# A change to a kernel

A Trainium2 kernel in Tile for eight cores. Each change is traced through the code before it is run; then its result is given, and at the end why.

## The inputs

From the reference program:

~~~python
D_MODEL = 1024
BATCH = 1
SEQ = 256
DEPTH = 2
N_MIXERS = 2
PLE_DIM = 256
FFN_HIDDEN = ((8 * D_MODEL // 3 + 255) // 256) * 256
DA_HEADS = 8
DA_HEAD_DIM = D_MODEL // (2 * DA_HEADS)
Q_BLOCK = 128
NA_HEADS = 16
NA_HEAD_DIM = D_MODEL // NA_HEADS
GRID_W = 64
NA_KR = 8
NA_KC = 16
NORM_EPS = 1e-6
SUBLN_EPS = 1e-5
DEPTH_2 = 1
N_META = 16
D_MIX = D_MODEL
HEAD_DIM = 64
D_ATTN = D_MIX // 2
N_ATTN_HEADS = D_ATTN // HEAD_DIM
D_CONV = D_MIX - D_ATTN
N_CONV_GROUPS = D_CONV // HEAD_DIM
CONV_WIDTH = 3
D_FF = 4 * D_MODEL
EPS = 1e-5
NEG_INF = -1e30
D_IN_PROJ = 3 * D_ATTN + N_ATTN_HEADS + 3 * D_CONV
_drawn_inputs = setup_float32
def setup_float32(seed=0):
    out = dict(first_inputs(seed))
    for name, value in second_inputs(seed + 1).items():
        if name != "x":
            out[name + "_2"] = value
    return out
def setup_float32(seed=0):
    import zlib
    import numpy as np
    out = dict(_drawn_inputs(seed))
    spreads = {}
    factors = {'norm_ple': 4.416,
     'da_lambda_k1': 8.0,
     'da_lambda_q2': 8.0,
     'out_norm_g_2': 3.834,
     'norm_mlp_g_2': 3.586,
     'final_norm_g_2': 2.697}
    for name, (base, spread) in spreads.items():
        noise = np.random.default_rng([zlib.crc32(name.encode()), seed]).standard_normal(out[name].shape)
        drawn = base * np.exp(spread * noise) if base else spread * noise
        out[name] = __import__('jax').numpy.asarray(drawn.astype(out[name].dtype))
    for name, factor in factors.items():
        out[name] = (out[name] * factor).astype(out[name].dtype)
    return out
def setup_inputs():
    return {k: jnp.asarray(v).astype(jnp.bfloat16) for k, v in setup_float32(0).items()}
~~~

## The kernel

This version passes the check below. Parts that the changes do not touch are left out, as marked.

~~~python
import math
import numpy as np
import ml_dtypes
import concourse.bass as bass
import concourse.tile as tile
from concourse import mybir
F32 = mybir.dt.float32
BF = mybir.dt.bfloat16
AF = mybir.ActivationFunctionType
ALU = mybir.AluOpType
AX = mybir.AxisListType
G8 = [list(range(8))]
C8 = ("core_a", "core_b", "hbm")
BIG = 1.0e30
def input_shard_spec():
    return {
        "x": (None, C8, None),
        "p": (None, None, C8, None),
        "na_rpb": (None, C8, None, None),
        "da_w_o": (None, C8, None),
        "ffn_w_gate": (None, None, C8),
        "ffn_w_up": (None, None, C8),
# ... lines 23 to 27 left out
def _consts():
# ... lines 29 to 37 left out
    nam = np.tile(nam, (2, 4))
# ... lines 39 to 46 left out
    c = np.concatenate([ident, ident[::-1], blk, np.ones((128, 128), np.float32)], 1)
    return (dist.astype(ml_dtypes.bfloat16), np.ascontiguousarray(slopes), nam.astype(ml_dtypes.bfloat16),
            cm.astype(ml_dtypes.bfloat16), c.astype(ml_dtypes.bfloat16))
E_ = mybir.EngineType
WIN_NS = 2400
EARLY = 16
def kernel(tc, ins, outs):
    nc = tc.nc
    out = outs[0]
    dist_np, slopes_np, nam_np, cm_np, c_np = _consts()
    dist_d = nc.inline_tensor(dist_np, name="dist_c")
    slopes_d = nc.inline_tensor(slopes_np, name="slopes_c")
    nam_d = nc.inline_tensor(nam_np, name="nam_c")
# ... lines 60 to 62 left out
    with ExitStack() as es:
        W = es.enter_context(tc.sbuf_pool(name="wts", bufs=1))
        A = es.enter_context(tc.sbuf_pool(name="act", bufs=1))
        T = es.enter_context(tc.sbuf_pool(name="tmp", bufs=1))
        RX = es.enter_context(tc.sbuf_pool(name="rxp", bufs=3))
        PS = es.enter_context(tc.psum_pool(name="ps", bufs=7))
        PSW = es.enter_context(tc.psum_pool(name="psw", bufs=1))
        es.enter_context(tc.manual_schedule(engines={E_.PE, E_.Activation, E_.DVE, E_.SP}))
        V, S_, P = nc.vector, nc.scalar, nc.tensor
        def ps(shape, dt=F32):
            t = PS.tile([128, 512 if dt == F32 else 1024], dt, name="ps", tag="ps")
            n = int(np.prod(shape[1:]))
            v = t[0:shape[0], 0:n]
            if len(shape) == 3:
                v = v.rearrange("p (a b) -> p a b", a=shape[1])
            return v
        def wt(name, shape):
            if name == "wo0":
                return W.tile(shape, BF, name=name)
            if name[:2] == "wo" or name[:3] == "wpg":
                return W.tile(shape, BF, name=name, tag="wo", bufs=3)
            if name[:3] == "wpp":
                return W.tile(shape, BF, name=name, tag=name, bufs=1)
            if name in ("wqkv0", "wqkv1", "w2"):
                return W.tile(shape, BF, name=name, tag="wq", bufs=2)
            return W.tile(shape, BF, name=name)
        SYNC = mybir.DependencyInfo(mybir.DependencyClass.Sync, mybir.DependencyReason.DATA)
        issued = []
        gates, marks, latest = [], {}, [None]
        hold = []
        def ld(o, i, after=None):
            d = nc.sync.dma_start(out=o, in_=i)
            shape = [int(x) for x in o.shape]
            run = shape[-1] * 2
            t = int(np.prod(shape)) * 2 / 330.0 * min(2.0, max(1.0, 512.0 / run))
            issued.append((d, t))
            if hold:
                gates.append((d, hold.pop()))
            n, tot = len(issued) - 1, t
            while n > 0 and tot < (WIN_NS if len(issued) > EARLY else 2800) and len(issued) - n < 8:
                n -= 1
                tot += issued[n][1]
            if tot >= WIN_NS:
                tc.add_manual_dep(d.ins, issued[n][0].ins.name, SYNC, reason="load window")
            if after is not None:
                tc.add_manual_dep(d.ins, after.ins.name, SYNC, reason="behind the send")
        LNEXP = "natural_log_exp_and_others"
        gq = nc.gpsimd
        idt = A.tile([128, 128], BF, name="idt")
        gq.memset(idt[:], 0.0)
        gq.affine_select(out=idt[:], in_=idt[:], compare_op=ALU.not_equal, fill=1.0, base=0, pattern=[[-1, 128]], channel_multiplier=1)
        ident = idt[:]
        x_sb = A.tile([32, 1024], BF, name="x_sb")
        ld(x_sb[:], ins["x"][0])
        g1 = A.tile([16, 128], BF, name="g1")
        S_.dma_start(out=g1[:], in_=ins["norm_mix"][:, :].rearrange("l (k p) -> (l k) p", p=128))
        S_.preload_act_table_set(LNEXP)
        dist = A.tile([128, 2, 256], BF, name="dist")
        S_.dma_start(out=dist[:], in_=dist_d[:, :, :])
        pid = nc.sync.partition_id()
        pidg = gq.partition_id()
        wz = A.tile([128, 512], BF, name="wz")
        V.memset(wz[:], 0.0)
        tri = A.tile([128, 272], BF, name="tri")
        gq.memset(tri[:], 8.0)
        gq.affine_select(out=tri[:], in_=tri[:], compare_op=ALU.is_ge, fill=0.0, base=0, pattern=[[1, 272]], channel_multiplier=-1)
        ones_t = A.tile([128, 128], BF, name="ones_t")
        V.memset(ones_t[:], 1.0)
        ones = ones_t[:]
        one32 = A.tile([1, 1], F32, name="one32")
        V.memset(one32[:], 1.0)
        gA = A.tile([5, 128], BF, name="gA")
        V.memset(gA[:], 0.0)
        gB = A.tile([32, 128], BF, name="gB")
        gC = A.tile([39, 128], BF, name="gC")
        V.memset(gC[:], 0.0)
        eps6 = A.tile([128, 1], F32, name="eps6")
        gq.memset(eps6[:], 1e-6)
        eps5 = A.tile([128, 1], F32, name="eps5")
        gq.memset(eps5[:], 1e-5)
        ones32 = A.tile([64, 128], F32, name="ones32")
        gq.memset(ones32[:], 1.0)
        eps56 = A.tile([128, 1], F32, name="eps56")
        gq.memset(eps56[:], 1e-11)
        for i, n in enumerate(["da_lambda_q1", "da_lambda_k1", "da_lambda_q2", "da_lambda_k2"]):
            gq.dma_start(out=gA[1 + i:2 + i, 0:64], in_=ins[n][0:1, :])
        gq.dma_start(out=gA[0:1, :], in_=ins["da_subln"][0:1, :])
        csb = A.tile([128, 256], BF, name="csb")
        rident, blk = csb[:, 0:128], csb[:, 128:256]
        slope = A.tile([128, 1], F32, name="slope")
        bff = A.tile([128, 1], F32, name="bff")
        bfb = A.tile([128, 1], BF, name="bfb")
        bqb = A.tile([128, 128], BF, name="bqb")
        p_sb = A.tile([32, 2, 256], BF, name="p_sb")
        meta_sb = A.tile([16, 1024], BF, name="meta_sb")
        nam = A.tile([128, 256], BF, name="nam")
        cm = A.tile([128, 2, 272], BF, name="cm")
        nabf = A.tile([128, 2, 6, 64], BF, name="nabf")
        wqkv, wo, wg, wu, wd, wpg, wpp = [], [], [], [], [], [], []
        def rows(t, s, n, p0=0, p1=128):
            for i in range(n):
                ld(t[p0:p1, i, 0:512], s[:, i, 0:512])
                ld(t[p0:p1, i, 512:1024], s[:, i, 512:1024])
        def qkv_part(t, src, i, n, after=None):
            sv = src[0, :, bass.ds(pid * 128 + 1024 * i, 128)].rearrange("(k p) c -> p k c", p=128)
            for j in range(8 // n):
                ld(t[:, n * j:n * j + n, 128 * i:128 * i + 128], sv[:, n * j:n * j + n, :], after)
        def load_o(l, src):
            n = 1 if l == 0 else 8
            t = wt(f"wo{l}", [128, n, 1024])
            rows(t, src[0].rearrange("(k p) c -> p k c", p=128), n)
            wo.append(t)
        def load_ffn(l):
            load_gu(l)
            load_wd(l)
            load_wpp(l)
        def load_gu(l):
            for lst, nm, src in ((wg, "wg", ins["ffn_w_gate"]), (wu, "wu", ins["ffn_w_up"])):
                t = wt(f"{nm}{l}", [128, 8, 352])
                sv = src[l].rearrange("(k p) c -> p k c", p=128)
                for j in range(4):
                    ld(t[:, 2 * j:2 * j + 2, :], sv[:, 2 * j:2 * j + 2, :])
                lst.append(t)
        def load_wd(l):
            t = wt(f"wd{l}", [128, 3, 1024])
            for k in range(3):
                n = 128 if k < 2 else 96
                for j in range(2):
                    ld(t[0:n, k, 512 * j:512 * j + 512], ins["ffn_w_down"][l, 128 * k:128 * k + n, 512 * j:512 * j + 512])
            wd.append(t)
        def load_wpp(l):
            t = wt(f"wpp{l}", [128, 2, 1024])
            rows(t, ins["ple_w_proj"][l].rearrange("(k p) c -> p k c", p=128), 2)
            wpp.append(t)
        def load_ple(l):
            t = wt(f"wpg{l}", [128, 8, 1024])
            rows(t, ins["ple_w_gate"][l].rearrange("(k p) c -> p k c", p=128), 8)
            wpg.append(t)
        wps = PSW.tile([128, 512], F32, name="wps")
        def warm(n, dep=None, w=256):
            r = wz[:] if dep is None else dep
            for _ in range(n):
                P.matmul(wps[:, 0:w], wz[:, 0:128], r[:, 0:w], start=True, stop=True)
        GN = {}
        def gains(src, n, nm):
            pt = ps([128, n], BF)
            P.transpose(pt, src, ident[0:n, 0:n])
            t = A.tile([128, n], F32, name=nm)
            V.tensor_copy(t[:], pt)
            return t
        def gbc(n, w, j=None):
            g = GN[n] if j is None else GN[n][:, 4 * j:4 * j + 4]
            return g.unsqueeze(2).to_broadcast([128, 8 if j is None else 4, w])
        def rsqrt(shape, ss, n, eps, tag=""):
            lnv = T.tile(shape, F32, name="lnv", tag=f"lnv{shape[1]}{tag}")
            S_.activation(lnv[:], ss, AF.Ln, bias=eps[:], scale=1.0 / n)
            rs = T.tile(shape, F32, name="rs", tag=f"rs{shape[1]}{tag}", bufs=2 if shape[1] == 32 else 1)
            latest[0] = S_.activation(rs[:], lnv[:], AF.Exp, scale=-0.5)
            return rs
        def flat(t):
            return t[:].rearrange("p k t -> p (k t)")
        def square(h3, tag, dve=False, scale=1.0):
            sq = T.tile([128, 4, 32], BF, name="sq", tag=tag)
            if dve:
                V.tensor_tensor(out=sq[:], in0=h3, in1=h3, op=ALU.mult)
            else:
                S_.activation(sq[:], h3, AF.Square, scale=scale)
            return sq
        def sumsq(sqs):
            ss = ps([128, 32])
            for k in range(8):
                P.matmul(ss, ones, sqs[k // 4][:, k % 4, :], start=(k == 0), stop=(k == 7))
            return ss
        def scaled(h3, g, j, dt=BF, tag="hg"):
            hg = T.tile([128, 4, 32], dt, name="hg", tag=f"{tag}{j}", bufs=2 if tag == "hg" else 1)
            return hg, V.tensor_tensor(out=hg[:], in0=h3, in1=gbc(g, 32, j), op=ALU.mult)
        def preload():
            S_.preload_act_table_set(LNEXP)
        ncoll = [0]
        def xchg(items):
            i = ncoll[0]
            ncoll[0] += 1
            marks[i] = latest[0]
            dsts = []
            for j, (src, shape, dt, tag, kind, pat) in enumerate(items):
                if tag[:3] == "wpp":
                    dsts.append(W.tile(shape, dt, name=f"rx{i}_{j}", tag=tag, bufs=1))
                    continue
                dsts.append(RX.tile(shape, dt, name=f"rx{i}_{j}", tag=tag, bufs={"half": 4, "rs": 2, "small": 2}[tag]))
            with tc.collective(replica_groups=G8, shared_outs=[d[:] for d in dsts], sems=len(items)) as cc:
                incs = []
                for j, (src, shape, dt, tag, kind, pat) in enumerate(items):
                    incs.append(cc.remote_dma_broadcast_einops(dsts[j][:], src, remote_sem=cc.sems[j], **{kind: pat}))
                for j, inc in enumerate(incs):
                    cc.wait_inc(cc.sems[j], inc, acquire=[dsts[j][:]])
            return dsts
        def gather(hg, rs, extra=()):
            its = [(hg[j][:], [128, 4, 8, 32], BF, "half", "repeat", "R p k t -> S p k R t") for j in range(2)]
            its.append((rs[:], [128, 8, 32], F32, "rs", "repeat", "R p t -> S p R t"))
            its += list(extra)
            r = xchg(its)
            ag = [r[j][:].rearrange("p k r t -> p k (r t)") for j in range(2)]
            return [ag, r[2][:].rearrange("p r t -> p (r t)")] + r[3:]
        def mmh(acc, wsl, ag, j):
            for k in range(4):
                P.matmul(acc, wsl(4 * j + k), ag[j][:, k, :], start=(j == 0 and k == 0), stop=(j == 1 and k == 3))
        def cols_half(rhs, w, j):
            acc = ps([128, 4, 32])
            for m in range(4):
                mm = 4 * j + m
                for k in range(8):
                    P.matmul(acc[:, m, :], w[:, k, 128 * mm:128 * mm + 128], rhs[:, k, :], start=(k == 0), stop=(k == 7))
            return acc
        def residual(h, acc, name):
            hnew = A.tile([128, 4, 32], F32, name=name)
            V.tensor_tensor(out=hnew[:], in0=h, in1=acc, op=ALU.add)
            return hnew
        def rscol(rsb):
            acc = ps([128, 2])
            for tt in range(2):
                P.matmul(acc[:, tt:tt + 1], rsb[0:1, 128 * tt:128 * tt + 128], one32[:], start=True, stop=True)
            t = T.tile([128, 2], F32, name="rsc", tag="rsc")
            S_.copy(t[:], acc)
            return t
        def diag(r):
            d = T.tile([128, 128], BF, name="dg", tag="dg", bufs=4)
            V.tensor_scalar(out=d[:], in0=ident, scalar1=r, scalar2=None, op0=ALU.mult)
            return d
        def ttr(S, bias, w, mx, sc):
            ns = T.tile([128, 272], F32, name="ns", tag="ns", bufs=4)
            V.tensor_tensor_reduce(out=ns[:, 0:w], in0=S, in1=bias, op0=ALU.add, op1=ALU.min, scale=-sc, scalar=3.0e38, accum_out=mx)
            return ns
        def expo(ns, w, mx, sm=None):
            p_ = T.tile([128, 272], BF, name="p_", tag="p_", bufs=4)
            S_.activation(p_[:, 0:w], ns[:, 0:w], AF.Exp, bias=mx, scale=-1.0, **({} if sm is None else {"accum_out": sm}))
            return p_
        warm(6, None, 512)
# ... lines 300 to 324 left out
        load_ple(1)
        w2 = wt("w2", [128, 8, 385])
        w_in = ins["w_in_2"][0]
        offs = [0, 1544, 512, 2056, 2568, 1024]
        for i, o in enumerate(offs):
            ld(w2[:, :, 64 * i:64 * i + 64], w_in[:, bass.ds(pid * 64 + o, 64)].rearrange("(k p) c -> p k c", p=128))
        ld(w2[:, :, 384:385], w_in[:, bass.ds(pid + 1536, 1)].rearrange("(k p) c -> p k c", p=128))
        t = wt("wo2", [128, 8, 1024])
        for i in range(2):
            sv = ins["w_out_2"][0, 512 * i:512 * i + 512].rearrange("(k p) c -> p k c", p=64)
            for j in range(8):
                ld(t[64 * i:64 * i + 64, j, :], sv[:, j, :])
        wo.append(t)
        wf1 = wt("wf1", [128, 8, 512])
        hold.append(8)
        sv = ins["w_ff1_2"][0].rearrange("(k p) c -> p k c", p=128)
        for j in range(8):
            ld(wf1[:, j, :], sv[:, j, :])
        wf2 = wt("wf2", [128, 4, 1024])
        rows(wf2, ins["w_ff2_2"][0].rearrange("(k p) c -> p k c", p=128), 4)
        ss = sumsq(sqs)
        warm(5, flat(hg[1]), 128)
        rs = rsqrt([128, 32], ss, 1024, eps6)
        h = []
        for j in range(2):
            t = A.tile([128, 4, 32], F32, name=f"h0_{j}")
            V.tensor_copy(t[:], pt[:, 4 * j:4 * j + 4, :])
            h.append(t)
        ag, rsb = gather(hg, rs)
        def small_0(ld, pid):
            for i, n in [(0, "norm_ffn"), (1, "norm_ple")]:
# ... lines 356 to 358 left out
            ld(gC[0:8, :], ins["norm_final"][:].rearrange("(k p) -> k p", p=128))
            for i, n in enumerate(["norm_mix_g_2", "norm_mlp_g_2"]):
                ld(gC[8 + 8 * i:16 + 8 * i, :], ins[n][0].rearrange("(k p) -> k p", p=128))
            ld(gC[24:32, :], ins["final_norm_g_2"][:].rearrange("(k p) -> k p", p=128))
# ... lines 363 to 374 left out
            ld(cm[:], cm_d[:, :, :])
        small_0(lambda o, i: gq.dma_start(out=o, in_=i), pidg)
        ali = A.tile([128, 2, 256], BF, name="ali")
        V.tensor_scalar(out=ali[:], in0=dist[:], scalar1=slope[:], scalar2=None, op0=ALU.mult)
        pT = A.tile([128, 2, 2, 32], BF, name="pT")
        pp = []
        def ple_pre(l):
            pt = ps([128, 2, 32], BF)
            for k in range(2):
                P.transpose(pt[:, k, :], p_sb[:, l, 128 * k:128 * k + 128], ident[0:32, 0:32])
            V.tensor_copy(pT[:, l], pt)
            acc = ps([128, 8, 32])
            for m in range(8):
                for k in range(2):
                    P.matmul(acc[:, m, :], wpp[l][:, k, 128 * m:128 * m + 128], pT[:, l, k, :], start=(k == 0), stop=(k == 1))
            t = A.tile([128, 8, 32], BF, name=f"pp{l}")
            V.tensor_copy(t[:], acc)
            pp.append(t)
        def qk_psum(l, ag):
            w = wqkv[l]
            accs = [ps([128, 256]), ps([128, 256])]
            for j in range(2):
                for i in range(2):
                    mmh(accs[i], lambda k: w[:, k, 128 * i:128 * i + 128], ag, j)
            return accs
        def scores(q, k_):
            Ss = {}
            for i in range(2):
                for m in range(2):
                    Ss[i, m] = ps([128, 256])
                    P.matmul(Ss[i, m], q[64 * m:64 * m + 64, 128 * i:128 * i + 128], k_[64 * m:64 * m + 64, :], start=True, stop=True)
            return Ss
        def values(l, ag, rc_):
            acc = ps([128, 2, 128])
            for tt in range(2):
                for k in range(8):
                    P.matmul(acc[:, tt, :], ag[k // 4][:, k % 4, 128 * tt:128 * tt + 128], wqkv[l][:, k, 256:384], start=(k == 0), stop=(k == 7))
            v = T.tile([128, 2, 128], BF, name="v", tag="v")
            def fin():
                V.tensor_tensor(out=v[:], in0=acc, in1=rc_[:].unsqueeze(2).to_broadcast([128, 2, 128]), op=ALU.mult)
                return v
            return fin
        def attn0(ag, rsb):
            accs = qk_psum(0, ag)
            qk = []
            for i in range(2):
                sb = T.tile([128, 256], BF, name="qk", tag=f"qk{i}")
# ... lines 422 to 425 left out
            lamp32 = A.tile([64, 2], F32, name="lamp32")
            V.tensor_tensor(out=lamp32[:, 0:1], in0=gtA[0:64, 1:2], in1=gtA[0:64, 2:3], op=ALU.mult)
            V.tensor_tensor(out=lamp32[:, 1:2], in0=gtA[0:64, 3:4], in1=gtA[0:64, 4:5], op=ALU.mult)
            subg = A.tile([128, 1], F32, name="subg")
# ... lines 430 to 435 left out
            lame = A.tile([128, 2], F32, name="lame")
            S_.activation(lame[:], lps, AF.Exp)
            nlam = A.tile([128, 1], F32, name="nlam")
            mx = T.tile([128, 4], F32, name="mx", tag="mx")
            sm = T.tile([128, 4], F32, name="sm", tag="sm")
            rc = T.tile([128, 4], F32, name="rc", tag="rc")
# ... lines 442 to 449 left out
            aT = T.tile([128, 2, 2, 256], BF, name="aT", tag="aT")
            os_ = T.tile([128, 256], BF, name="os", tag="os")
            qs = [slice(0, 128), slice(128, 256)]
            def tr(i):
                V.reciprocal(rc[:, 2 * i:2 * i + 2], sm[:, 2 * i:2 * i + 2])
                d = [diag(rc[:, 2 * i:2 * i + 1])]
                nr1 = T.tile([128, 1], F32, name="nr1", tag="nr1", bufs=2)
# ... lines 457 to 469 left out
            def pv(i):
                o = ps([128, 128])
                for kt in range(2):
                    P.matmul(o, vt[0][:, kt, :], aT[:, 0, kt, qs[i]], start=(kt == 0), stop=(kt == 1))
                sq = T.tile([128, 128], BF, name="osq", tag="osq", bufs=2)
                S_.activation(sq[:], o, AF.Square)
                return o, sq
            def head_ss(sq):
                ss = ps([128, 128])
                P.matmul(ss, ones, sq[:], start=True, stop=True)
                return ss
# ... lines 481 to 486 left out
            lnv0 = T.tile([128, 128], F32, name="lnv", tag="lnv128_0")
            S_.activation(lnv0[:], ss0, AF.Ln, bias=eps5[:], scale=1.0 / 128)
            tr(1)
            rs0 = T.tile([128, 128], F32, name="rs", tag="rs128_0")
# ... lines 491 to 503 left out
        def attn1(ag, rsb):
            accs = qk_psum(1, ag)
            qk = []
            for i in range(2):
                sb = T.tile([128, 256], BF, name="qk", tag=f"qk{i}")
# ... lines 509 to 520 left out
            mx = T.tile([128, 4], F32, name="mx", tag="mx")
# ... lines 522 to 529 left out
            aT = T.tile([128, 2, 2, 256], BF, name="aT", tag="aT")
            os_ = T.tile([128, 256], BF, name="os", tag="os")
# ... lines 532 to 542 left out
            for i in range(2):
# ... lines 544 to 553 left out
                r = T.tile([128, 128], F32, name="rcp", tag=f"rs128_{i}")
                S_.activation(r[:], s, AF.Ln)
                S_.activation(r[:], r[:], AF.Exp, scale=-1.0)
                ob = T.tile([128, 128], F32, name="ob", tag=f"lnv128_{i}")
                V.tensor_tensor(out=ob[:], in0=o, in1=r[:], op=ALU.mult)
                latest[0] = V.tensor_scalar(out=os_[:, qs[i]], in0=ob[:], scalar1=gtC[:, 34:35], scalar2=None, op0=ALU.add)
            return os_
        class Norm:
            def __init__(self, g, dve=False, tag="hg", scale=1.0):
                self.scale_ = scale
                self.g, self.dve, self.hg, self.sq, self.hs, self.tag = g, dve, [], [], [], tag
            def half(self, hj):
                j = len(self.hg)
                self.hs.append(hj)
                self.hg.append(scaled(hj[:], self.g, j, tag=self.tag)[0])
                if not self.dve:
                    self.sq.append(square(hj[:], f"sq{j}", scale=self.scale_))
            def squares(self):
                if self.dve:
                    self.sq = [square(hj[:], f"sq{j}", True) for j, hj in enumerate(self.hs)]
            def scale(self, eps):
                self.squares()
                return rsqrt([128, 32], sumsq(self.sq), 1024, eps)
        def oproj_norm(h, os_, w, g, eps, name, fill=None, rows=False):
            n = Norm(g)
            hs = []
            if rows:
                total = down_rs(w, 1, [128], [os_[:]], lambda dep: (warm(8, dep, 128), warm(7)))
            else:
                (orx,) = xchg([(os_[:].rearrange("p (s t) -> p s t", s=8), [128, 8, 32], BF, "small", "rearrange", "R p S f -> S p R f")])
                warm(9, os_[:])
            for j in range(2):
                if rows:
                    acc = total(j)
                    if j == 0:
                        warm(4, os_[:])
                else:
                    acc = cols_half(orx, w, j)
                hs.append(residual(h[j][:], acc, f"{name}{j}"))
                n.half(hs[j])
            rs = n.scale(eps)
            ag, rsb = gather(n.hg, rs)
            if fill:
                fill(flat(n.hg[1]))
            else:
                warm(10, flat(n.hg[1]), 128)
            return hs, ag, rsb
        def down_rs(wdn, nk, kp, acts, fill):
            ys, accs = [], {}
            def mm(m, k):
                n = kp[k]
                P.matmul(accs[m], wdn[0:n, k, 128 * m:128 * m + 128], acts[k], start=(k == 0), stop=(k == nk - 1))
            def evac(m):
                src = accs[m].rearrange("p (s t) -> p s t", s=8)
                latest[0] = (V.tensor_copy if m % 2 == 0 else S_.copy)(ys[m // 4][:, :, m % 4, :], src)
            for j in range(2):
                ys.append(T.tile([128, 8, 4, 32], BF, name="y", tag=f"y{j}"))
# ... lines 611 to 624 left out
            fill(yw)
            def total(j):
                acc = ps([128, 4, 32])
                af = acc.rearrange("p a b -> p (a b)")
                for s in range(8):
                    P.matmul(af, ident, r[j][:, s, :], start=(s == 0), stop=(s == 7))
                return acc
            return total
        def ffn(ag, rsb, l, fill):
            kp = [128, 128, 96]
            g = [ps([kp[m], 256]) for m in range(3)]
            u = []
            def gm(m, j):
                mmh(g[m], lambda k: wg[l][:, k, 128 * m:128 * m + kp[m]], ag, j)
            for m, j in ((0, 0), (1, 0), (0, 1), (1, 1), (2, 0), (2, 1)):
                gm(m, j)
            es, acts = [], []
            def gate(m):
                e = T.tile([128, 256], F32, name="e", tag="e", bufs=3)
                V.tensor_tensor(out=e[0:kp[m]], in0=g[m], in1=rsb[0:kp[m]], op=ALU.mult)
                S_.activation(e[0:kp[m]], e[0:kp[m]], AF.Silu)
                es.append(e)
            def gate2(m):
                V.tensor_tensor(out=es[m][0:kp[m]], in0=es[m][0:kp[m]], in1=rsb[0:kp[m]], op=ALU.mult)
            gate(0)
            gate(1)
            gate2(0)
            gate(2)
            gate2(1)
            act = T.tile([128, 3, 256], BF, name="actv", tag="actv")
            for m in range(3):
                n = kp[m]
                acc = ps([n, 256])
                for j in range(2):
                    mmh(acc, lambda k: wu[l][:, k, 128 * m:128 * m + n], ag, j)
                if m == 1:
                    gate2(2)
                V.tensor_tensor(out=act[0:n, m, :], in0=es[m][0:n], in1=acc, op=ALU.mult)
                acts.append(act[0:n, m, :])
            total = down_rs(wd[l], 3, kp, acts, fill)
            if l == 0:
                preload()
            return total
        def ple(h, total, l, g, mid=None, scale=1.0):
            n = Norm(f"ple{l}")
            hs, z = [], [ps([128, 4, 32]), ps([128, 4, 32])]
            def zpass(j, mh):
                for m in range(4):
                    mm = 4 * mh + m
                    for k in range(4):
                        P.matmul(z[mh][:, m, :], wpg[l][:, 4 * j + k, 128 * mm:128 * mm + 128], n.hg[j][:, k, :],
                                 start=(j == 0 and k == 0 and m == 0), stop=(j == 1 and k == 3 and m == 3))
            accs = [total(0)]
            if mid:
                mid()
            else:
                warm(6)
            accs.append(total(1))
            for j in range(2):
                hs.append(residual(h[j][:], accs[j], f"hf{l}{j}"))
                n.half(hs[j])
            zpass(0, 0)
            zpass(0, 1)
            ss = sumsq(n.sq)
            zpass(1, 0)
            zpass(1, 1)
            warm(8, flat(n.hg[1]), 128)
            warm(7, wz)
            rs = rsqrt([128, 32], ss, 1024, eps6)
            es = []
            for j in range(2):
                zr = T.tile([128, 4, 32], F32, name="zr", tag=f"zr{j}")
                V.tensor_tensor(out=zr[:], in0=z[j], in1=rs[:].unsqueeze(1).to_broadcast([128, 4, 32]), op=ALU.mult)
                V.tensor_scalar(out=zr[:], in0=zr[:], scalar1=-80.0, scalar2=None, op0=ALU.max)
                es.append(zr)
            sg = []
            for j in range(2):
                S_.activation(es[j][:], es[j][:], AF.Exp, scale=-1.0)
                S_.activation(es[j][:], es[j][:], AF.Ln, bias=1.0)
                e = T.tile([128, 4, 32], BF, name="ple", tag=f"ple{j}")
                S_.activation(e[:], es[j][:], AF.Exp, scale=-1.0)
                sg.append(e)
            warm(1, flat(sg[0]), 128)
            warm(8)
            nn = Norm(g, scale=scale)
            out_ = []
            for j in range(2):
                V.tensor_tensor(out=sg[j][:], in0=sg[j][:], in1=pp[l][:, 4 * j:4 * j + 4, :], op=ALU.mult)
                t = A.tile([128, 4, 32], F32, name=f"hp{l}{j}")
                V.tensor_tensor(out=t[:], in0=hs[j][:], in1=sg[j][:], op=ALU.add)
                out_.append(t)
                nn.half(t)
            return out_, nn
        def fillp(l):
            def f(dep):
                warm(2, dep, 128)
                ple_pre(l)
                warm(2, dep, 128)
                warm(5)
            return f
        os_ = attn0(ag, rsb)
        nab = A.tile([128, 2, 2, 256], BF, name="nab")
        gts = []
        def fill0(dep):
            for hh in range(2):
                for i in range(2):
                    pt = ps([128, 256])
                    P.matmul(pt, rident, nabf[:, hh, 2 - 2 * i:6 - 2 * i, :].rearrange("p a b -> p (a b)"), start=True, stop=True)
                    V.scalar_tensor_tensor(out=nab[:, hh, i, :], in0=pt, scalar=8.0, in1=nam[:], op0=ALU.mult, op1=ALU.add)
            warm(6, dep, 128)
            warm(6)
        h, ag, rsb = oproj_norm(h, os_, wo[0], "ffn0", eps6, "ha0", fill0, True)
        total = ffn(ag, rsb, 0, lambda dep: warm(6))
        h, nn = ple(h, total, 0, "mix1", lambda: ple_pre(0))
        rs = nn.scale(eps6)
        ag, rsb = gather(nn.hg, rs)
        gtC = gains(gC[:], 39, "gtC")
        for i, n in enumerate(["final", "mix2", "mlp2", "final2"]):
            GN[n] = gtC[:, 8 * i:8 * i + 8]
        V.tensor_copy(bqb[:], gtC[:, 32:33].to_broadcast([128, 128]))
        gfm = A.tile([128, 8], F32, name="gfm")
        V.tensor_tensor(out=gfm[:], in0=GN["final"], in1=GN["mix2"], op=ALU.mult)
        GN["fm"] = gfm[:]
        cdg = A.tile([128, 3, 64], BF, name="cdg")
        for i in range(3):
            gq.tensor_scalar(out=cdg[64:128, i, :], in0=idt[64:128, 64:128], scalar1=gtC[64:128, 36 + i:37 + i], scalar2=None, op0=ALU.mult)
        warm(14, flat(nn.hg[1]), 128)
        os_ = attn1(ag, rsb)
        h, ag, rsb = oproj_norm(h, os_, wo[1], "ffn1", eps6, "ha1", fillp(1))
        mn = T.tile([128, 8, 16], BF, name="mn", tag="mn")
        def fill1(dep):
# ... lines 756 to 759 left out
            mh = T.tile([128, 8, 16], F32, name="mh", tag="mh")
            V.tensor_copy(mh[:], pt)
            sq = T.tile([128, 8, 16], BF, name="msq", tag="msq")
            V.tensor_tensor(out=sq[:], in0=mh[:], in1=mh[:], op=ALU.mult)
            V.tensor_tensor(out=mh[:], in0=mh[:], in1=gbc("mix2", 16), op=ALU.mult)
            ss = ps([128, 16])
            for k in range(8):
                P.matmul(ss, ones, sq[:, k, :], start=(k == 0), stop=(k == 7))
            preload()
            rsm = rsqrt([128, 16], ss, 1024, eps5)
            gq.tensor_tensor(out=mn[:], in0=mh[:], in1=rsm[:].unsqueeze(1).to_broadcast([128, 8, 16]), op=ALU.mult)
        total = ffn(ag, rsb, 1, fill1)
        h, nn = ple(h, total, 1, "fm", scale=1e-5 ** 0.5)
        hf, sqb = [], []
        for j in range(2):
            t = A.tile([128, 4, 32], F32, name=f"hfin{j}")
            V.tensor_tensor(out=t[:], in0=h[j][:], in1=gbc("final", 32, j), op=ALU.mult)
            hf.append(t)
            sqb.append(square(t[:], f"sqb{j}"))
        warm(3, flat(nn.hg[1]), 128)
        warm(3)
        ssx = ps([128, 32])
        for i, sq in enumerate(nn.sq + sqb):
            for k in range(4):
                P.matmul(ssx, ones, sq[:, k, :], start=(i == 0 and k == 0), stop=(i == 3 and k == 3))
        ss1 = sumsq(nn.sq)
        lnx = T.tile([128, 32], F32, name="lnx", tag="ln1")
        S_.activation(lnx[:], ssx, AF.Ln, bias=eps56[:], scale=1.0 / 1024)
        warm(7)
        rsx = T.tile([128, 32], F32, name="rsx", tag="rsx")
        latest[0] = S_.activation(rsx[:], lnx[:], AF.Exp, scale=-0.5)
        marks["rsx"] = latest[0]
        rs1 = rsqrt([128, 32], ss1, 1024 * 1e-5, eps6)
        ag, rsb = gather(nn.hg, rsx)
        h = []
        for j in range(2):
            t = A.tile([128, 4, 32], F32, name=f"h2_{j}")
            V.tensor_tensor(out=t[:], in0=hf[j][:], in1=rs1[:].unsqueeze(1).to_broadcast([128, 4, 32]), op=ALU.mult)
            h.append(t)
        wa = lambda k: w2[:, k, 0:128]
        wb = lambda k: w2[:, k, 128:256]
        wuu = lambda k: w2[:, k, 256:320]
        lo, hi = slice(0, 64), slice(64, 128)
        qs = [slice(0, 128), slice(128, 256)]
        kc = T.tile([128, 272], BF, name="kc", tag="kc")
        kc2 = T.tile([128, 272], F32, name="kc2", tag="fx")
        z = T.tile([128, 272], BF, name="z", tag="z")
        v2 = T.tile([128, 3, 64], BF, name="v2", tag="v2")
        accm = ps([128, 2, 16])
        for i, (w, r0) in enumerate([(wb, 0), (wuu, 64)]):
            for k in range(8):
                P.matmul(accm[r0:128, i, :], w(k), mn[:, k, :], start=(k == 0), stop=(k == 7))
        vm = ps([16, 65])
        for k in range(8):
            P.matmul(vm, mn[:, k, :], w2[:, k, 320:385], start=(k == 0), stop=(k == 7))
        lsg = [[T.tile([128, 3], BF, name="lsg", tag=f"lsg{i}{m}") for m in range(2)] for i in range(2)]
        def neg_log_sigmoid(x, n, c0, c1):
            w = c1 - c0
            fa, fn, f32 = (T.tile([128, w], F32, name="lsx", tag=f"lsx{w}{t}") for t in range(3))
            S_.activation(fa[0:n], x, AF.Abs, bias=bff[0:n])
            S_.activation(fa[0:n], fa[0:n], AF.Exp, scale=-1.0)
            V.tensor_scalar(out=fn[0:n], in0=x, scalar1=bff[0:n], scalar2=0.0, op0=ALU.add, op1=ALU.min)
            S_.activation(fa[0:n], fa[0:n], AF.Ln, bias=1.0)
            def rest():
                m = int(c0 == 2)
                V.tensor_tensor(out=lsg[0][m][0:n, c0:c1], in0=fa[0:n], in1=fn[0:n], op=ALU.subtract)
                V.tensor_tensor(out=f32[0:n], in0=fa[0:n], in1=fn[0:n], op=ALU.subtract)
                V.tensor_tensor(out=lsg[1][m][0:n, c0:c1], in0=f32[0:n], in1=lsg[0][m][0:n, c0:c1], op=ALU.subtract)
            return rest
        rest = neg_log_sigmoid(vm[:, 64:65], 16, 2, 3)
        V.tensor_copy(kc[:, 0:16], accm[:, 0, :])
        V.tensor_tensor(out=z[hi, 0:16], in0=kc[hi, 0:16], in1=accm[hi, 1, :], op=ALU.mult)
        rest()
        S_.copy(v2[0:16, 2, :], vm[:, 0:64])
        acc_b, acc_a, vacc = ps([128, 256]), ps([128, 256]), ps([128, 2, 65])
        mmh(acc_b, wb, ag, 0)
        mmh(acc_a, wa, ag, 0)
        for tt in range(2):
            for k in range(8):
                P.matmul(vacc[:, tt, :], ag[k // 4][:, k % 4, 128 * tt:128 * tt + 128], w2[:, k, 320:385], start=(k == 0), stop=(k == 7))
        mmh(acc_b, wb, ag, 1)
        racc = ps([128, 2])
        for tt in range(2):
            P.matmul(racc[:, tt:tt + 1], rsb[0:1, 128 * tt:128 * tt + 128], one32[:], start=True, stop=True)
        mmh(acc_a, wa, ag, 1)
        kws = [144, 272]
        S = {i: ps([128, kws[i]]) for i in (1, 0)}
        for i in (1, 0):
            for p_ in range(2):
                P.matmul(S[i], lsg[p_][1][0:16, 2:3].to_broadcast([16, 128]), tri[0:16, 0:kws[i]], start=(p_ == 0), stop=False)
        acc_u = ps([128, 256])
        rc_ = T.tile([128, 2], F32, name="rsc", tag="rsc")
        V.tensor_copy(rc_[:], racc)
        fx = T.tile([128, 2], F32, name="fx", tag="lsx")
        V.tensor_tensor(out=fx[:], in0=vacc[:, :, 64], in1=rc_[:], op=ALU.mult)
        rest = neg_log_sigmoid(fx[:], 128, 0, 2)
        V.tensor_tensor(out=kc[:, 16:272], in0=acc_b, in1=rsb, op=ALU.mult)
        gq.tensor_tensor(out=kc2[hi, 16:272], in0=kc[hi, 16:272], in1=rsb[hi], op=ALU.mult)
        qb = T.tile([128, 256], BF, name="qb", tag="qk0")
        V.tensor_tensor(out=qb[:], in0=acc_a, in1=rsb, op=ALU.mult)
        rest()
        for tt in range(2):
            S_.activation(v2[:, tt, :], vacc[:, tt, 0:64], AF.Copy, scale=rc_[:, tt:tt + 1])
        mmh(acc_u[hi], wuu, ag, 0)
        for i in (1, 0):
            P.matmul(S[i], qb[0:64, qs[i]], kc[0:64, 0:kws[i]], start=False, stop=False)
        for i in (1, 0):
            for p_ in range(2):
                for kt in range(i + 1):
                    P.matmul(S[i][:, 16 + 128 * kt:kws[i]], lsg[p_][0][:, kt:kt + 1].to_broadcast([128, 128]), tri[:, 0:kws[i] - 16 - 128 * kt],
                             start=False, stop=(p_ == 1 and kt == i))
        mmh(acc_u[hi], wuu, ag, 1)
        prs = {}
        mx = T.tile([128, 4], F32, name="mx", tag="mx")
        sm = T.tile([128, 4], F32, name="sm", tag="sm")
        for i in (1, 0):
            ns = ttr(S[i], cm[:, i, 0:kws[i]], kws[i], mx[:, i:i + 1], 0.125)
            prs[i] = expo(ns, kws[i], mx[:, i:i + 1], sm[:, i:i + 1])
        V.tensor_tensor(out=z[hi, 16:272], in0=kc2[hi, 16:272], in1=acc_u[hi, :], op=ALU.mult)
        y2 = T.tile([128, 256], F32, name="y2", tag="y2")
        os_ = T.tile([128, 256], BF, name="os", tag="os")
        warm(3)
        aT = T.tile([128, 2, 2, 256], BF, name="aT", tag="aT")
        aTm = [T.tile([16, 128], BF, name="aTm", tag=f"aTm{i}") for i in range(2)]
# ... lines 884 to 888 left out
        P.matmul(pt0[0:16, 1, :], prs[0][:, 0:16], ident, start=True, stop=True)
        V.tensor_copy(aT[:, 0, 0:2, qs[1]], pt1)
        S_.copy(aTm[1][:], pt1m)
        S_.copy(aT[:, 1, 0, 0:128], pt0[:, 0, :])
        S_.copy(aTm[0][:], pt0[0:16, 1, :])
        es2 = T.tile([128, 2], BF, name="es2", tag="es2")
        V.scalar_tensor_tensor(out=es2[:], in0=sm[:, 0:2], scalar=64.0 * 1e-5, in1=sm[:, 0:2], op0=ALU.mult, op1=ALU.mult)
        cvp = ps([128, 256])
        for j in range(3):
            P.matmul(cvp[hi], cdg[hi, j, :], z[hi, 14 + j:270 + j], start=(j == 0), stop=(j == 2))
        V.tensor_tensor(out=y2[hi, :], in0=cvp[hi, :], in1=qb[hi, :], op=ALU.mult)
        sqc = T.tile([128, 256], BF, name="sqc", tag="sqc")
        V.tensor_tensor(out=sqc[hi, :], in0=y2[hi, :], in1=y2[hi, :], op=ALU.mult)
        epsv = A.tile([128, 1], F32, name="epsv")
        gq.memset(epsv[lo, :], 0.0)
        gq.memset(epsv[hi, :], 1e-5)
        os = {}
        for i in (1, 0):
            os[i] = ps([64, 128])
            for kt in range(i + 1):
                P.matmul(os[i], v2[:, kt, :], aT[:, 0, kt, qs[1]] if i else aT[:, 1, 0, 0:128], start=(kt == 0), stop=False)
            P.matmul(os[i], v2[0:16, 2, :], aTm[i][:], start=False, stop=True)
            S_.activation(sqc[lo, qs[i]], os[i], AF.Square)
            warm(2)
        for i in (1, 0):
            ss = ps([128, 128])
            P.matmul(ss[lo], blk[:, 0:64], sqc[:, qs[i]], start=True, stop=False)
            P.matmul(ss[hi], blk[:, 64:128], sqc[:, qs[i]], start=True, stop=True)
            P.matmul(ss[lo], es2[:, i:i + 1].to_broadcast([128, 64]), ident, start=False, stop=True)
            warm(0 if i else 9)
            rs = T.tile([128, 128], F32, name="rsh", tag=f"rs128_{i}")
            S_.activation(rs[:], ss, AF.Ln, bias=epsv[:], scale=1.0 / 64)
            latest[0] = S_.activation(rs[:], rs[:], AF.Exp, scale=-0.5)
            V.scalar_tensor_tensor(out=os_[lo, qs[i]], in0=os[i], scalar=gtC[lo, 35:36], in1=rs[lo, :], op0=ALU.mult, op1=ALU.mult)
            V.scalar_tensor_tensor(out=os_[hi, qs[i]], in0=y2[hi, qs[i]], scalar=gtC[hi, 35:36], in1=rs[hi, :], op0=ALU.mult, op1=ALU.mult)
        h, ag, rsb = oproj_norm(h, os_, wo[2], "mlp2", eps5, "h2a")
        act = T.tile([128, 4, 256], BF, name="act2", tag="act2")
        accs = [ps([128, 256]) for _ in range(4)]
        for j in range(2):
            for m in range(2):
                mmh(accs[m], lambda k: wf1[:, k, 128 * m:128 * m + 128], ag, j)
        for m in range(2, 4):
            for j in range(2):
                mmh(accs[m], lambda k: wf1[:, k, 128 * m:128 * m + 128], ag, j)
        for m in range(4):
            rl = T.tile([128, 256], F32, name="rl", tag="e", bufs=3)
            V.scalar_tensor_tensor(out=rl[:], in0=accs[m], scalar=0.0, in1=rsb, op0=ALU.max, op1=ALU.mult)
            S_.activation(act[:, m, :], rl[:], AF.Square)
        total = down_rs(wf2, 4, [128] * 4, [act[:, m, :] for m in range(4)], lambda dep: warm(6, dep, 128))
        hgf, sqs = [], []
        for j in range(2):
            t = residual(h[j][:], total(j), f"h2f{j}")
            hgf.append(scaled(t[:], "final2", j)[0])
            sqs.append(square(t[:], f"sq{j}"))
# ... lines 943 to 952 left out
        ot = T.tile([128, 256], BF, name="ot", tag="ot")
        V.tensor_scalar(out=ot[:], in0=po.rearrange("p a b -> p (a b)"), scalar1=rsf[:], scalar2=None, op0=ALU.mult)
        orx = xchg([(ot[64 * a:64 * a + 64, :], [64, 8, 256], BF, f"wpp{a}", "repeat", "R p f -> S p R f") for a in range(2)])
        for j in range(4):
            eng = nc.sync if j % 2 == 0 else nc.scalar
            eng.dma_start(out=out[0, :, 256 * j:256 * j + 256].rearrange("(r t) c -> t r c", t=32),
                          in_=orx[j // 2][32 * (j % 2):32 * (j % 2) + 32, :, :])
        for d, nm in gates:
            tc.add_manual_dep(d.ins, marks[nm].ins.name, SYNC, reason="behind the send")
~~~

## The check

Each version is built for the chip and then run in the instruction-level simulator with its race detector on. The run must end, and the outputs must be finite and agree with the reference within bounds. A version can fail by a data race, a semaphore race, a deadlock, NaN or inf, wrong values, a read of memory that it has not written, or a refusal by the build. The simulator fills memory that was never written with NaN and refuses most reads of bytes that still belong to an earlier tile. Tile gives a tile its slot at its first write; tiles of one tag take their slots in the order in which the code first writes them, while other ready work may be reordered; a deadlock over slots is found when the kernel is built.

## Change 1, to the kernel above

~~~diff
--- before.py
+++ after.py
@@ -50,6 +50,7 @@
 E_ = mybir.EngineType
 WIN_NS = 2400
 EARLY = 16
+BEHIND = {}
 def kernel(tc, ins, outs):
     nc = tc.nc
     out = outs[0]
@@ -89,15 +90,14 @@
         SYNC = mybir.DependencyInfo(mybir.DependencyClass.Sync, mybir.DependencyReason.DATA)
         issued = []
         gates, marks, latest = [], {}, [None]
-        hold = []
         def ld(o, i, after=None):
             d = nc.sync.dma_start(out=o, in_=i)
             shape = [int(x) for x in o.shape]
             run = shape[-1] * 2
             t = int(np.prod(shape)) * 2 / 330.0 * min(2.0, max(1.0, 512.0 / run))
             issued.append((d, t))
-            if hold:
-                gates.append((d, hold.pop()))
+            if len(issued) - 1 in BEHIND:
+                gates.append((d, BEHIND[len(issued) - 1]))
             n, tot = len(issued) - 1, t
             while n > 0 and tot < (WIN_NS if len(issued) > EARLY else 2800) and len(issued) - n < 8:
                 n -= 1
@@ -336,7 +336,6 @@
                 ld(t[64 * i:64 * i + 64, j, :], sv[:, j, :])
         wo.append(t)
         wf1 = wt("wf1", [128, 8, 512])
-        hold.append(8)
         sv = ins["w_ff1_2"][0].rearrange("(k p) c -> p k c", p=128)
         for j in range(8):
             ld(wf1[:, j, :], sv[:, j, :])
@@ -665,7 +664,7 @@
             if l == 0:
                 preload()
             return total
-        def ple(h, total, l, g, mid=None, scale=1.0):
+        def ple(h, total, l, g, mid=None, scale=1.0, tail=lambda: warm(8)):
             n = Norm(f"ple{l}")
             hs, z = [], [ps([128, 4, 32]), ps([128, 4, 32])]
             def zpass(j, mh):
@@ -705,7 +704,7 @@
                 S_.activation(e[:], es[j][:], AF.Exp, scale=-1.0)
                 sg.append(e)
             warm(1, flat(sg[0]), 128)
-            warm(8)
+            tail()
             nn = Norm(g, scale=scale)
             out_ = []
             for j in range(2):
@@ -769,7 +768,26 @@
             rsm = rsqrt([128, 16], ss, 1024, eps5)
             gq.tensor_tensor(out=mn[:], in0=mh[:], in1=rsm[:].unsqueeze(1).to_broadcast([128, 8, 16]), op=ALU.mult)
         total = ffn(ag, rsb, 1, fill1)
-        h, nn = ple(h, total, 1, "fm", scale=1e-5 ** 0.5)
+        wa = lambda k: w2[:, k, 0:128]
+        wb = lambda k: w2[:, k, 128:256]
+        wuu = lambda k: w2[:, k, 256:320]
+        lo, hi = slice(0, 64), slice(64, 128)
+        qs = [slice(0, 128), slice(128, 256)]
+        kc = T.tile([128, 272], BF, name="kc", tag="kc")
+        kc2 = T.tile([128, 272], F32, name="kc2", tag="fx")
+        z = T.tile([128, 272], BF, name="z", tag="z")
+        v2 = T.tile([128, 3, 64], BF, name="v2", tag="v2")
+        pre = {}
+        def meta_mm():
+            accm = ps([128, 2, 16])
+            for i, (w, r0) in enumerate([(wb, 0), (wuu, 64)]):
+                for k in range(8):
+                    P.matmul(accm[r0:128, i, :], w(k), mn[:, k, :], start=(k == 0), stop=(k == 7))
+            vm = ps([16, 65])
+            for k in range(8):
+                P.matmul(vm, mn[:, k, :], w2[:, k, 320:385], start=(k == 0), stop=(k == 7))
+            pre["m"] = accm, vm
+        h, nn = ple(h, total, 1, "fm", scale=1e-5 ** 0.5, tail=meta_mm)
         hf, sqb = [], []
         for j in range(2):
             t = A.tile([128, 4, 32], F32, name=f"hfin{j}")
@@ -785,7 +803,6 @@
         ss1 = sumsq(nn.sq)
         lnx = T.tile([128, 32], F32, name="lnx", tag="ln1")
         S_.activation(lnx[:], ssx, AF.Ln, bias=eps56[:], scale=1.0 / 1024)
-        warm(7)
         rsx = T.tile([128, 32], F32, name="rsx", tag="rsx")
         latest[0] = S_.activation(rsx[:], lnx[:], AF.Exp, scale=-0.5)
         marks["rsx"] = latest[0]
@@ -796,22 +813,7 @@
             t = A.tile([128, 4, 32], F32, name=f"h2_{j}")
             V.tensor_tensor(out=t[:], in0=hf[j][:], in1=rs1[:].unsqueeze(1).to_broadcast([128, 4, 32]), op=ALU.mult)
             h.append(t)
-        wa = lambda k: w2[:, k, 0:128]
-        wb = lambda k: w2[:, k, 128:256]
-        wuu = lambda k: w2[:, k, 256:320]
-        lo, hi = slice(0, 64), slice(64, 128)
-        qs = [slice(0, 128), slice(128, 256)]
-        kc = T.tile([128, 272], BF, name="kc", tag="kc")
-        kc2 = T.tile([128, 272], F32, name="kc2", tag="fx")
-        z = T.tile([128, 272], BF, name="z", tag="z")
-        v2 = T.tile([128, 3, 64], BF, name="v2", tag="v2")
-        accm = ps([128, 2, 16])
-        for i, (w, r0) in enumerate([(wb, 0), (wuu, 64)]):
-            for k in range(8):
-                P.matmul(accm[r0:128, i, :], w(k), mn[:, k, :], start=(k == 0), stop=(k == 7))
-        vm = ps([16, 65])
-        for k in range(8):
-            P.matmul(vm, mn[:, k, :], w2[:, k, 320:385], start=(k == 0), stop=(k == 7))
+        accm, vm = pre["m"]
         lsg = [[T.tile([128, 3], BF, name="lsg", tag=f"lsg{i}{m}") for m in range(2)] for i in range(2)]
         def neg_log_sigmoid(x, n, c0, c1):
             w = c1 - c0
@@ -838,10 +840,10 @@
             for k in range(8):
                 P.matmul(vacc[:, tt, :], ag[k // 4][:, k % 4, 128 * tt:128 * tt + 128], w2[:, k, 320:385], start=(k == 0), stop=(k == 7))
         mmh(acc_b, wb, ag, 1)
+        mmh(acc_a, wa, ag, 1)
         racc = ps([128, 2])
         for tt in range(2):
             P.matmul(racc[:, tt:tt + 1], rsb[0:1, 128 * tt:128 * tt + 128], one32[:], start=True, stop=True)
-        mmh(acc_a, wa, ag, 1)
         kws = [144, 272]
         S = {i: ps([128, kws[i]]) for i in (1, 0)}
         for i in (1, 0):
@@ -910,17 +912,20 @@
             P.matmul(os[i], v2[0:16, 2, :], aTm[i][:], start=False, stop=True)
             S_.activation(sqc[lo, qs[i]], os[i], AF.Square)
             warm(2)
+        rs = {}
         for i in (1, 0):
             ss = ps([128, 128])
             P.matmul(ss[lo], blk[:, 0:64], sqc[:, qs[i]], start=True, stop=False)
             P.matmul(ss[hi], blk[:, 64:128], sqc[:, qs[i]], start=True, stop=True)
             P.matmul(ss[lo], es2[:, i:i + 1].to_broadcast([128, 64]), ident, start=False, stop=True)
-            warm(0 if i else 9)
-            rs = T.tile([128, 128], F32, name="rsh", tag=f"rs128_{i}")
-            S_.activation(rs[:], ss, AF.Ln, bias=epsv[:], scale=1.0 / 64)
-            latest[0] = S_.activation(rs[:], rs[:], AF.Exp, scale=-0.5)
-            V.scalar_tensor_tensor(out=os_[lo, qs[i]], in0=os[i], scalar=gtC[lo, 35:36], in1=rs[lo, :], op0=ALU.mult, op1=ALU.mult)
-            V.scalar_tensor_tensor(out=os_[hi, qs[i]], in0=y2[hi, qs[i]], scalar=gtC[hi, 35:36], in1=rs[hi, :], op0=ALU.mult, op1=ALU.mult)
+            rs[i] = T.tile([128, 128], F32, name="rsh", tag=f"rs128_{i}")
+            S_.activation(rs[i][:], ss, AF.Ln, bias=epsv[:], scale=1.0 / 64)
+        warm(9)
+        for i in (1, 0):
+            latest[0] = S_.activation(rs[i][:], rs[i][:], AF.Exp, scale=-0.5)
+            V.scalar_tensor_tensor(out=os_[lo, qs[i]], in0=os[i], scalar=gtC[lo, 35:36], in1=rs[i][lo, :], op0=ALU.mult, op1=ALU.mult)
+        gq.scalar_tensor_tensor(out=os_[hi, qs[1]], in0=y2[hi, qs[1]], scalar=gtC[hi, 35:36], in1=rs[1][hi, :], op0=ALU.mult, op1=ALU.mult)
+        V.scalar_tensor_tensor(out=os_[hi, qs[0]], in0=y2[hi, qs[0]], scalar=gtC[hi, 35:36], in1=rs[0][hi, :], op0=ALU.mult, op1=ALU.mult)
         h, ag, rsb = oproj_norm(h, os_, wo[2], "mlp2", eps5, "h2a")
         act = T.tile([128, 4, 256], BF, name="act2", tag="act2")
         accs = [ps([128, 256]) for _ in range(4)]
~~~

### Trace

1. Inventory, in diff order.
 - `BEHIND = {}` is added, `hold` goes, and `ld` tests `len(issued) - 1 in BEHIND`. This touches `gates` and the waits on SP loads.
 - `hold.append(8)` goes from before the `wf1` loads.
 - `ple` gains `tail=lambda: warm(8)`, and `tail()` stands where `warm(8)` stood.
 - `wa`, `wb`, `wuu`, `lo`, `hi`, `qs` and the tile objects `kc` (tag `kc`), `kc2` (tag `fx`), `z` and `v2` are made before `ple(…, 1, …)`. The meta matmuls become `meta_mm`, run as the tail of layer 1, with two `ps` tiles.
 - `warm(7)` after `lnx` goes.
 - The old definitions go, and `accm, vm = pre["m"]` takes their place.
 - `mmh(acc_a, wa, ag, 1)` moves before `racc`.
 - The norm in the last hunk is split: both `Ln` steps first, `warm(9)`, then both `Exp` steps, and one quarter of `os_` is written by `gq.scalar_tensor_tensor`. Tags `rs128_0` and `rs128_1`.

2. Gates. Previously the first `wf1` load popped 8 from `hold` and joined `gates`, so it waited on `marks[8]`. Now `BEHIND` is empty, `gates` stays `[]`, and the closing loop `for d, nm in gates` makes no trip. Could that wait have protected the destination? `wf1 = wt("wf1", [128, 8, 512])` misses the prefixes `wo`, `wpg`, `wpp` and the list with `w2`, so it reaches the last `W.tile` under its own tag in a pool of one buffer and is written only by these eight loads. No earlier tile owns those bytes. Its readers, `mmh(accs[m], lambda k: wf1...)`, are tracked by tile and follow the writes. The windows between loads, `issued[n][0]`, still point only backwards. The lost edge controlled when traffic started, and no data hung on it.

3. Names and closures. `meta_mm` reads `wb`, `wuu`, `mn`, `w2` and `pre`. All are bound before the `ple` call: `w2` at its load, `mn` just before `fill1`, `pre = {}` just above. The outer `z` does not alter `ple`, where `hs, z = [], [...]` is local. Could an earlier outer `qs` alter `attn1`? Both of its layers run before either position of the outer assignment, so the move cannot reach it. `ple(0)` uses the default `warm(8)`.

4. Tile objects made earlier. A tile takes its slot at first write. The first writes of `kc`, `z`, `v2` and `kc2` remain `V.tensor_copy(kc[:, 0:16], ...)`, `V.tensor_tensor(out=z[hi, 0:16], ...)`, `S_.copy(v2[0:16, 2, :], ...)` and `gq.tensor_tensor(out=kc2[hi, 16:272], ...)`, all at their old places. Their order within a tag and their occupied time do not grow.

5. Are the operands of `meta_mm` ready without a cycle? `mn` is written by `gq.tensor_tensor(out=mn[:], ...)` in `fill1`, from `mh` and `rsm`. `fill1` is passed to `ffn(ag, rsb, 1, fill1)`, whose `down_rs` calls `fill(yw)`; this comes before `ple(1)`. The printed producers of `mn` need nothing from `ple(1)`.
 `w2` is on SP directly after `load_ple(1)`. `ple(1)` already reads `wpg1` in `zpass` ahead of the tail, so that load must finish without the tail. `w2` uses tag `wq` with two slots after `wqkv0` and `wqkv1`, so it needs `wqkv0` released. Its last reader is in `attn0`. The later `wo2`, `wf1` and `wf2` loads stand behind `w2` in SP order and cannot hold it. All seven `w2` transfers are tracked as writers, so the matmuls wait for completions and not merely for issue.

6. Slots of `ps` (seven). In `ple(1)` the tiles are `z[0]`, `z[1]`, total 0, total 1 and `ss`. By `warm(1, flat(sg[0]), 128)`, `sg[0]` exists, which means that `zr` for both halves was placed earlier on DVE, and `rs` after `ss`. None of those reads needs the tail. `accm` and `vm` then take two slots.
 Number from there: `accm` 0, `vm` 1, `ssx` 2, `ss1` 3, `acc_b` 4, `acc_a` 5, `vacc` 6, `racc` 7, `S[1]` 8, `S[0]` 9, `acc_u` 10. Under strict rotation `racc` waits for `accm`, `S[1]` for `vm`, `S[0]` for `ssx`, and `acc_u` for `ss1`.
 Does a reader of those need a later PE result? `accm` is read by the `kc` copy and the `z` product. `vm` is read by `neg_log_sigmoid(vm...)` and `S_.copy(v2[0:16, 2, :], ...)`. `ssx` and `ss1` are read by the two `Ln` steps. All precede in ACT and DVE order any reader of `acc_b` or later tiles. The chain drains.
 The pair now lives across the gather, but only `ssx` and `ss1` are allocated meanwhile. That makes four slots.

7. PSUM bits of the moved groups. For `i=0`, eight matmuls write `accm[0:128, 0, :]`, start at k=0 and stop at k=7. For `i=1` the output is `accm[64:128, 1, :]`, whose start clears the bits of quadrants 2 and 3 over the whole bank. Group 0 has finished and its data remains, since the Trainium skill's PSUM page says that `first_mm` clears bits and not data. `vm` is another tile and so another bank. Shapes: `wb` has 128 columns for 128 output partitions, `wuu` 64 for partitions 64 to 127, and the last slice 320:385 gives 65 against `ps([16, 65])`.

8. Removed `warm` calls. `warm` writes only `wps`, in pool `PSW`, and printed code never reads `wps`. Losing `warm(8)` in layer 1 and `warm(7)` drops PE work; the waits for `sg[0]` and for slots are attached by tile wherever an instruction needs them.

9. The `racc` move. `mmh(acc_a, wa, ag, 1)` ends the `acc_a` group opened by half 0: its first start was at j=0, k=0, and its stop is at j=1, k=3. `racc` has its own bank, so its two starts do not clear `acc_a`. Its readers, the `rc_` copy onward, stay below both.

10. The split norm. Trip i=1: `ss` gets lo start, hi start and stop, then the lo addition. The hi start touches quadrants 2 and 3, so the lo bits survive and `es2` accumulates. `rs[1]` takes tag `rs128_1`. Trip i=0 does the same with another `ps` tile and tag `rs128_0`. Live PSUM is `os[1]`, `os[0]`, two `ss`, and perhaps `cvp`: five. Every `ss` is freed by its own `Ln`, which needs no later PE work. Two `rs` tiles are live together, but under different tags, so one does not wait on the other. ACT order is Ln1, Ln0, Exp1, Exp0. Each `Exp` is in place and its same-engine read after write is tracked by tile.

11. The Pool instruction. `y2` is an F32 tile in `T`, `gtC` comes from `A`, `rs[1]` is an F32 tile in `T`, and `os_` is a BF tile in `T`. All four are in SBUF, so the ban on PSUM for GpSimd is not met; the products that read `os[i]` stay on `V`. All start at partition 64, with 64 rows by 128 columns, and the scalar is `[64, 1]`. Does Pool accept this form at all? The Trainium skill does not list `scalar_tensor_tensor` for GpSimd, nor does it exclude it. The kernel already uses `gq.tensor_scalar` with a pointer scalar and `gq.tensor_tensor`, which are near relatives but not proof. A residual risk of refusal remains.
 Ordering: `y2[hi]` is written by V and `rs[1]` by ACT, so both are cross-engine edges that tile records. The outputs are os_[hi, 128:256] on Pool, and os_[lo] twice plus os_[hi, 0:128] on V. Together they cover all four quarters once. If tile orders them more coarsely, the edges follow program order and form no cycle.

12. Later use of `rs` and `latest[0]`. `rs` is now a dict, while `oproj_norm` assigns its own `rs`. The omitted ending uses `rsf` in the printed line; how it is formed is unseen, but it is not under the changed name. `latest[0]` feeds `marks`, which nothing reads with `gates` empty. Arithmetic is unchanged: the same products and scales, moved between engines.

13. Weighing. No certain fault was found. The riskiest data access is the early read of `w2` and `mn` in `meta_mm`; it is closed by the SP position of `w2` directly after `wpg1` and by `fill1` running inside `ffn` before `ple(1)`. The other doubt is whether the builder takes the Pool form of `scalar_tensor_tensor`, with all operands in SBUF and aligned. The forecast is a pass, with a build refusal as the likeliest failure.

Verdict before the run: it passes the check (chance of passing: 87 in 100).

### Result

The version was refused by the build.

~~~text
ValueError: I-1958: Engine Pool is invalid for TensorScalarPtr instruction. Must be DVE. A scalar_tensor_tensor runs only on the Vector engine (DVE), and the compiler refuses the program. Use nc.vector.scalar_tensor_tensor
~~~

## Trying a fix

Step 11 found this fault and left it as a residual risk. The refusal of `scalar_tensor_tensor` on engine Pool, which must be DVE, is the line `gq.scalar_tensor_tensor(out=os_[hi, qs[1]], ...)`, the only such call on `gq` in the printed code. That quarter needs a Vector instruction with the same operands.

~~~diff
--- before.py
+++ after.py
@@ -925,5 +925,5 @@
             latest[0] = S_.activation(rs[i][:], rs[i][:], AF.Exp, scale=-0.5)
             V.scalar_tensor_tensor(out=os_[lo, qs[i]], in0=os[i], scalar=gtC[lo, 35:36], in1=rs[i][lo, :], op0=ALU.mult, op1=ALU.mult)
-        gq.scalar_tensor_tensor(out=os_[hi, qs[1]], in0=y2[hi, qs[1]], scalar=gtC[hi, 35:36], in1=rs[1][hi, :], op0=ALU.mult, op1=ALU.mult)
+        V.scalar_tensor_tensor(out=os_[hi, qs[1]], in0=y2[hi, qs[1]], scalar=gtC[hi, 35:36], in1=rs[1][hi, :], op0=ALU.mult, op1=ALU.mult)
         V.scalar_tensor_tensor(out=os_[hi, qs[0]], in0=y2[hi, qs[0]], scalar=gtC[hi, 35:36], in1=rs[0][hi, :], op0=ALU.mult, op1=ALU.mult)
         h, ag, rsb = oproj_norm(h, os_, wo[2], "mlp2", eps5, "h2a")
~~~

The patched product is the form the kernel used on `V` before the change, with all three inputs starting at partition 64. It adds no tile and reads only `y2`, `gtC` and `rs[1]`, all written earlier in program order, so no cycle arises. What remains is a second fault hidden by the refusal, most likely in the seven `ps` slots around `meta_mm` or in the emptied `gates`. Both were traced as sound, so a pass is likely. Chance of passing: 85 in 100.

The patched version passed the check.

The run confirms that the refused call was the only obstacle for the check; the patched version was not run on a chip. The patch cures the fault and gives up one part of the change, the quarter of `os_` computed on Pool. The cause says that it "needs a Vector instruction". It does not: `tensor_scalar` and `tensor_tensor`, which the kernel already issues on `gq`, could likely form the same product there.

## Why change 1 failed

The rule is the message's: a `scalar_tensor_tensor` runs only on the Vector engine. The engine and the operation are refused together, whatever the shapes, the memory of the operands or the order of events. Before the change the loop wrote both `os_[hi, qs[i]]` quarters with `V.scalar_tensor_tensor`, so the rule was kept.

On a chip. The build refuses this version, so no program exists and nothing reaches a chip.

The trace in hindsight. Step 11 went wrong. It asked "Does Pool accept this form at all?", noted that `gq.tensor_scalar` and `gq.tensor_tensor` are "near relatives but not proof", left the question open, and step 13 still forecast a pass. An operation moved to a new engine was weighed by the memory of its operands and by its neighbours, while the operation itself stayed unchecked. The printed code held a hint: every earlier `scalar_tensor_tensor` is issued on `V`, while `gq` compute with tensor inputs is limited to `affine_select`, `tensor_scalar` and `tensor_tensor`. That is no rule by itself; the message supplies it.

Step 3 says of `attn1` that "Both of its layers run before either position"; the printed code calls `attn1` once, for layer 1. That call stands before either position, so the step's conclusion holds.

Step 12 says `latest[0]` feeds `marks`, "which nothing reads with `gates` empty"; that holds for the printed lines. Step 6 says that every reader of `accm`, `vm`, `ssx` and `ss1` precedes the readers of `acc_b` on DVE and ACT, which the printed order bears out. The patched version passed with these parts of the change in place.

To carry over. When a change moves an instruction to another engine, check that this engine takes that very operation, and treat the two-operation form `scalar_tensor_tensor` as Vector only. Legal operands and the presence of `tensor_scalar` or `tensor_tensor` on `gq` do not show it.
